# A change to a kernel

A Trainium2 kernel in Tile. Each change is traced through the code before it is run; then its result is given, and at the end why.

## The inputs

From the reference program:

~~~python
D_MODEL = 2048
BATCH = 1
SEQ = 512
DEPTH = 1
HEAD_DIM = 128
N_HEADS = D_MODEL // HEAD_DIM
DIFF_HEADS = N_HEADS // 4
FOX_HEADS = (N_HEADS - DIFF_HEADS) // 2
SB_HEADS = N_HEADS - DIFF_HEADS - FOX_HEADS
DIFF_QK_DIM = HEAD_DIM // 2
FOX_W = FOX_HEADS * HEAD_DIM
SB_W = SB_HEADS * HEAD_DIM
DIFF_W = DIFF_HEADS * HEAD_DIM
DIFF_QK_W = DIFF_HEADS * 2 * DIFF_QK_DIM
MIX_W = FOX_W + SB_W + DIFF_W
SPLIT_SIZES = (FOX_W, FOX_W, FOX_W, FOX_W,
               SB_W, SB_W, SB_W, SB_W,
               DIFF_QK_W, DIFF_QK_W, DIFF_W, DIFF_W,
               FOX_HEADS)
VALUE_COLS = (False, False, True, False,
              False, False, True, False,
              False, False, True, False,
              False)
IN_W = sum(SPLIT_SIZES)
Q_BLOCK = 128
DEEPNORM_ALPHA = (2 * DEPTH) ** 0.25
DEEPNORM_BETA = (8 * DEPTH) ** -0.25
LN_EPS = 1e-5
SUBLN_EPS = 1e-5
NEG_INF = -1e30
kernel_name = "hybrid_fox_stickbreak_diffattn_deepnorm"
def setup_inputs(seed: int = 0) -> dict:
    key = jax.random.key(seed)
    ks = jax.random.split(key, 8)
    x = jax.random.normal(ks[0], (BATCH, SEQ, D_MODEL), jnp.float32)
    col_scale = jnp.concatenate([
        jnp.full((n,), DEEPNORM_BETA if is_v else 1.0, jnp.float32)
        for n, is_v in zip(SPLIT_SIZES, VALUE_COLS)])
    w_in = jax.random.normal(ks[1], (DEPTH, D_MODEL, IN_W), jnp.float32) * (D_MODEL ** -0.5) * col_scale
    b_f = jax.random.uniform(ks[2], (DEPTH, FOX_HEADS), jnp.float32, 1.0, 5.0)
    diff_lambda = 0.1 * jax.random.normal(ks[3], (DEPTH, 4, DIFF_QK_DIM), jnp.float32)
    diff_subln_g = 1.0 + 0.02 * jax.random.normal(ks[4], (DEPTH, HEAD_DIM), jnp.float32)
    w_out = jax.random.normal(ks[5], (DEPTH, MIX_W, D_MODEL), jnp.float32) * (MIX_W ** -0.5) * DEEPNORM_BETA
    ln_g = 1.0 + 0.02 * jax.random.normal(ks[6], (DEPTH, D_MODEL), jnp.float32)
    ln_b = 0.02 * jax.random.normal(ks[7], (DEPTH, D_MODEL), jnp.float32)
    return {"x": x, "w_in": w_in, "b_f": b_f, "diff_lambda": diff_lambda,
            "diff_subln_g": diff_subln_g, "w_out": w_out, "ln_g": ln_g, "ln_b": ln_b}
def setup_inputs(seed=0):
    import zlib
    import numpy as np
    out = dict(_drawn_inputs(seed))
    spreads = {}
    factors = {'b_f': 26.68, 'diff_lambda': 8.0, 'diff_subln_g': 32.197, 'ln_g': 7.761, 'ln_b': 7.89}
    for name, (base, spread) in spreads.items():
        noise = np.random.default_rng([zlib.crc32(name.encode()), seed]).standard_normal(out[name].shape)
        drawn = base * np.exp(spread * noise) if base else spread * noise
        out[name] = __import__('jax').numpy.asarray(drawn.astype(out[name].dtype))
    for name, factor in factors.items():
        out[name] = (out[name] * factor).astype(out[name].dtype)
    return out
~~~

## The kernel

This version passes the check below. Parts that the changes do not touch are left out, as marked.

~~~python
import math
from contextlib import ExitStack
import concourse.bass as bass
import concourse.tile as tile
from concourse import mybir
from concourse._compat import with_exitstack
from concourse.masks import make_identity
F32 = mybir.dt.float32
F32R = mybir.dt.float32r
AF = mybir.ActivationFunctionType
ALU = mybir.AluOpType
AX = mybir.AxisListType
P = 128
S = 512
D = 2048
NT = S // P
NK = D // P
KC = 2
HD = 128
NF, NS, ND = 6, 6, 4
FW, SW, DW = NF * HD, NS * HD, ND * HD
O_FQ, O_FK, O_FV, O_FG = 0, FW, 2 * FW, 3 * FW
O_SQ = 4 * FW
O_SK, O_SV, O_SG = O_SQ + SW, O_SQ + 2 * SW, O_SQ + 3 * SW
O_DQ = O_SQ + 4 * SW
O_DK, O_DV, O_DG = O_DQ + DW, O_DQ + 2 * DW, O_DQ + 3 * DW
O_FF = O_DQ + 4 * DW
BIG = 1.0e30
ALPHA = 2.0 ** 0.25
LAM_INIT = 0.8 - 0.6 * math.exp(-0.3 * 0)
LN_EPS = 1e-5
SUB_EPS = 1e-5
PSUM = bass.MemoryType.PSUM
ORDER = list(range(NF, NF + NS + ND)) + list(range(NF))
def head_cols(h):
    if h < NF:
        base, w, j = 0, FW, h
    elif h < NF + NS:
        base, w, j = O_SQ, SW, h - NF
    else:
        base, w, j = O_DQ, DW, h - NF - NS
    return tuple(base + i * w + j * HD for i in range(4))
def runs(cols):
    out = []
    for i, c in enumerate(cols):
        if out and out[-1][1] + out[-1][2] == c:
            out[-1][2] += HD
        else:
            out.append([i * HD, c, HD])
    return out
SJ = (1, 2, 3)
CJ = tuple(j for j in range(NK // 4) if j not in SJ)
NRES = 3
AHEAD = 2
T0 = 32
TU = 16
PAIRS = [(ORDER[2 * p], ORDER[2 * p + 1]) for p in range(NK // 2)]
SEVEN = (1, 5, 7, 6, 2, 4, 3)
BANK = {1: ("a", 0), 6: ("a", 1), 5: ("b", 0), 7: ("b", 1), 2: ("c", 0), 4: ("c", 1), 3: ("d", 0)}
H2 = S // 2
XTAGS = ["t", "ptl", "e", "pth", "ptl", "e", "ptl", "e"]
SECOND = [60] * 7 + [55]
@with_exitstack
def trunk(ctx, tc, x, xt, w_first, w_in, w_ff, b_f, lam_p, subln_g, w_out, ln_g, ln_b, out):
    nc = tc.nc
    V, A, G, T = nc.vector, nc.scalar, nc.gpsimd, nc.tensor
    xf = x[0]
    of = out[0]
    const = ctx.enter_context(tc.tile_pool(name="const", bufs=1))
    wpool = ctx.enter_context(tc.tile_pool(name="wpool", bufs=2))
    kx = ctx.enter_context(tc.tile_pool(name="kx", bufs=1))
    dram = ctx.enter_context(tc.tile_pool(name="dram", bufs=1, space=bass.MemoryType.DRAM))
    ps_p = ctx.enter_context(tc.tile_pool(name="ps_p", bufs=1, space=PSUM))
    ps_a = ctx.enter_context(tc.tile_pool(name="ps_a", bufs=1, space=PSUM))
    def psL(name):
        return ps_a.tile([P, 512], F32, tag="L", bufs=2, name=name)
    def psT(name):
        return ps_a.tile([P, 512], F32, tag="T", bufs=1, name=name)
    def psO(name):
        return ps_a.tile([P, 512], F32, tag="O", bufs=1, name=name)
    pin = tc.keep_in_program_order
    def mm(ps, lhs, rhs, start, stop):
        pin(T.matmul(ps, lhs, rhs, start=start, stop=stop))
    def transpose(dst, src, idt):
        pin(T.transpose(dst, src, idt))
    def mm3(ps, ah, al, bh, bl, first, last, part=None):
        if part in (None, 0):
            mm(ps, ah, bh, first, False)
        if part in (None, 1):
            mm(ps, ah, bl, False, False)
        if part in (None, 2):
            mm(ps, al, bh, False, last)
    def low(lo, src, hi):
        V.tensor_tensor(out=lo, in0=src, in1=hi.bitcast(F32), op=ALU.subtract)
    def split(hi, lo, src, scale=None):
        if scale is None:
            A.copy(hi, src)
            low(lo, src, hi)
        else:
            A.activation(hi, src, AF.Copy, scale=scale)
            V.scalar_tensor_tensor(out=lo, in0=src, scalar=scale, in1=hi.bitcast(F32),
                                   op0=ALU.mult, op1=ALU.subtract)
    NJ = NK // KC
    NU = 4 * len(PAIRS)
    chunks = [("f", 0, j) for j in range(NJ)]
    chunks += [("u", u, j) for u in range(2, NU) for j in SJ + CJ]
    N_OUT = len(chunks)
    chunks += [("o", g, j) for g in range(4) for j in range(NJ)]
    ready = {}
    RES = N_OUT + 3 * NJ + NRES
    def raw_tile(name, shape):
        return wpool.tile(shape, F32, tag="raw", bufs=3, name=name)
    def part_tiles(name, shape, tag="t4"):
        return tuple(wpool.tile(shape, F32R, tag=f"{tag}{s}", bufs=2, name=f"w{s}{name}") for s in "hl")
    def load_chunk(n):
        kind, g, j = chunks[n]
        if kind == "u":
            raw = raw_tile(f"raw{n}", [P, 4, 256])
            nc.sync.dma_start(raw, w_in[g - 2, j])
            if j in SJ:
                ready[n] = seven(n, raw)
            else:
                parts = part_tiles(n, [P, 4, 256])
                split(*parts, raw)
                ready[n] = [tuple(t[:, k] for t in parts) for k in range(4)]
            return
        raw = raw_tile(f"raw{n}", [P, KC, 512])
        if kind == "f":
            nc.sync.dma_start(raw, w_first[j])
        else:
            nc.sync.dma_start(raw, w_out[g, j])
        if n >= RES or n % 3 == 2:
            ready[n] = []
            for k in range(KC):
                if n < RES:
                    hi, lo = part_tiles(f"{n}_{k}", [P, 512], "t2")
                elif slots_left:
                    hi, lo = kx_pair(slots_left.pop(0), [P, 512], f"w{n}_{k}")
                else:
                    hi, lo = [fin.tile([P, 512], F32R, name=f"w{n}_{k}{s}") for s in "hl"]
                ready[n].append((hi, lo))
                pin(A.copy(hi, raw[:, k]))
                pin(V.tensor_tensor(out=lo, in0=raw[:, k], in1=hi.bitcast(F32), op=ALU.subtract))
        else:
            parts = part_tiles(n, [P, KC, 512])
            split(*parts, raw)
            ready[n] = [tuple(t[:, k] for t in parts) for k in range(KC)]
    def seven(n, raw):
        b21, b22 = raw[:, 2:4, :P], raw[:, 2:4, P:]
        t = wpool.tile([P, 4, 2, P], F32, tag="t", bufs=1, name=f"t{n}")
        V.tensor_tensor(out=t[:, 0:2], in0=raw[:, :, P:].rearrange("p (b k) c -> p b k c", b=2),
                        in1=raw[:, 0:2].rearrange("p k (b c) -> p b k c", b=2), op=ALU.subtract)
        V.tensor_tensor(out=t[:, 2], in0=b22, in1=t[:, 0], op=ALU.subtract)
        V.tensor_tensor(out=t[:, 3], in0=b21, in1=t[:, 2], op=ALU.subtract)
        fa = part_tiles(f"a{n}", [P, 4, P], "t2")
        split(*fa, raw[:, :, :P])
        ft = part_tiles(f"t{n}", [P, 4, 2, P])
        split(*ft, t)
        fd = part_tiles(f"d{n}", [P, 2, P], "t1")
        split(*fd, b22)
        return {1: [f[:, 0:2] for f in fa], 2: [f[:, 2:4] for f in fa], 3: fd,
                5: [f[:, 0] for f in ft], 7: [f[:, 1] for f in ft],
                6: [f[:, 2] for f in ft], 4: [f[:, 3] for f in ft]}
    def load_late(dst, src):
        pin(nc.sync.dma_start(dst, src))
    events = {}
    clock = [0]
    def at_unit(u, fn):
        events.setdefault(u, []).append(fn)
    def tick():
        for fn in events.pop(clock[0], ()):
            fn()
        clock[0] += 1
    def load_ahead(n):
        if n + AHEAD < len(chunks) and n + AHEAD not in ready:
            load_chunk(n + AHEAD)
    ident = const.tile([P, P], F32, name="ident")
    make_identity(nc, ident)
    ones32 = const.tile([P, P], F32, name="ones32")
    V.memset(ones32, 1.0)
    warm = psO("warm")
    def warm_up(n):
        for _ in range(n):
            mm(warm[:, :P], ones32, ones32, True, True)
    warm_up(5)
    onesr = const.tile([P, P], F32R, name="onesr")
    V.tensor_copy(onesr, ones32)
    xh, xl = {}, {}
    xa, xb, xs = {}, {}, {}
    slots = []
    def x_slot(name):
        tags = (f"h{len(slots)}", f"l{len(slots)}")
        slots.append(tags)
        return tags
    def kx_pair(tags, shape, name):
        return tuple(kx.tile(shape, F32R, tag=t, name=f"{name}{s}") for t, s in zip(tags, "hl"))
    for j in SJ + CJ:
        if j in SJ:
            xa[j] = kx_pair(x_slot(j), [P, 2, H2], f"xa{j}")
        for kt in range(4 * j + (2 if j in SJ else 0), 4 * j + 4):
            xh[kt], xl[kt] = kx_pair(x_slot(j), [P, S], f"x{kt}")
        if j in SJ:
            xs[j] = [kx_pair(x_slot(j), [P, 2, H2], f"xs{j}_{s}") for s in range(4)]
    def x_parts(kt):
        j, i = divmod(kt, 4)
        if kt in xh:
            return [(slice(0, S), xh[kt], xl[kt])]
        return [(slice(0, H2), xa[j][0][:, i], xa[j][1][:, i]),
                (slice(H2, S), xb[j][0][:, i], xb[j][1][:, i])]
    slots_left = slots[NK:]
    mh, ml = {}, {}
    mixd = dram.tile([NK, P, S], F32, name="mixd")
    cd = dram.tile([NF, S], F32, name="cd")
    with ExitStack() as actx:
        at = actx.enter_context(tc.tile_pool(name="at", bufs=1))
        def wk(name, dt=F32):
            return at.tile([P, S], dt, tag="wk", bufs=7, name=name)
        def st(name):
            return at.tile([P, 1], F32, tag="st", bufs=24, name=name)
        xraw = {}
        for i, j in enumerate(SJ):
            xb[j] = tuple(at.tile([P, 2, H2], F32R, tag=t, bufs=b, name=f"xb{j}{s}")
                          for s, (t, b) in zip("hl", ((("g0", 1), ("g1", 1)), (("mx", 2), ("mx", 2)), (("vh0", 1), ("vl0", 1)))[i]))
        def load_x(n):
            pool = wpool if XTAGS[n] == "t" else at
            xraw[n] = pool.tile([P, 2, S], F32, tag=XTAGS[n], bufs=1, name=f"xr{n}")
            if n > 0:
                nc.sync.dma_start(xraw[n], xt[n])
        def split_x(n, ks=(0, 1)):
            j, i = divmod(n, 2)
            for k in ks:
                for cs, hi, lo in x_parts(4 * j + 2 * k + i):
                    split(hi, lo, xraw[n][:, k, cs])
        def x_sums(n):
            j, i = divmod(n, 2)
            r = xraw.pop(n)
            a11, a21, a12, a22 = r[:, 0, :H2], r[:, 0, H2:], r[:, 1, :H2], r[:, 1, H2:]
            s = wpool.tile([P, 4, H2], F32, tag="t", bufs=1, name=f"s{n}")
            G.tensor_tensor(out=s[:, 0], in0=a21, in1=a22, op=ALU.add)
            G.tensor_tensor(out=s[:, 1], in0=a11, in1=a21, op=ALU.subtract)
            G.tensor_tensor(out=s[:, 2], in0=s[:, 0], in1=a11, op=ALU.subtract)
            G.tensor_tensor(out=s[:, 3], in0=a12, in1=s[:, 2], op=ALU.subtract)
            for m in range(4):
                split(xs[j][m][0][:, i], xs[j][m][1][:, i], s[:, m])
        lam = const.tile([P, 1], F32, name="lam")
        g8 = const.tile([P, 1], F32, name="g8")
        def constants():
            lp = const.tile([P, 4, 64], F32, name="lp")
            load_late(lp, lam_p[0].rearrange("a b -> (a b)").partition_broadcast(P))
            lpp = const.tile([P, 2, 64], F32, name="lpp")
            V.tensor_mul(lpp, lp[:, 0::2, :], lp[:, 1::2, :])
            ls = const.tile([P, 2], F32, name="ls")
            V.tensor_reduce(out=ls, in_=lpp, op=ALU.add, axis=AX.X)
            le = const.tile([P, 2], F32, name="le")
            A.activation(le, ls, AF.Exp)
            V.tensor_sub(lam, le[:, 0:1], le[:, 1:2])
            V.tensor_scalar_add(lam, lam, LAM_INIT)
            load_late(g8, subln_g.rearrange("a d -> d a"))
            V.tensor_scalar_mul(g8, g8, 1.0 - LAM_INIT)
        ncq = const.tile([P, NT, NF], F32, name="ncq")
        ff = {}
        def ff_start():
            wf = at.tile([P, NK, NF], F32, name="wf")
            load_late(wf, w_ff)
            bfc = at.tile([NF, 1], F32, name="bfc")
            load_late(bfc, b_f.rearrange("a h -> h a"))
            wfs = at.tile([P, NK, 32 + NF], F32R, tag="pth", bufs=1, name="wfs")
            wz = at.tile([P, NK // 2, 32 + NF], F32, tag="wk", bufs=7, name="wz")
            V.memset(wz, 0.0)
            for i in range(2):
                V.tensor_copy(wfs[:, i * NK // 2:(i + 1) * NK // 2], wz)
            split(wfs[:, :, :NF], wfs[:, :, 32:], wf)
            ff.update(w=wfs, b=bfc)
        def ff_products(k0):
            wfs = ff["w"]
            if k0 == 0:
                ff["ps"] = psO("ffps")
            ps = ff["ps"]
            for kt in ff["order"][k0:k0 + 4]:
                for cs, hi, lo in x_parts(kt):
                    first = kt == ff["order"][0]
                    if first:
# ... lines 283 to 302 left out
        def ff_end():
            c = ff["c"]
            pc = psT("cqps")
            for i in range(NT):
                transpose(pc[:, i * NF:(i + 1) * NF], c[:, i * P:(i + 1) * P], ident[:NF, :NF])
            A.activation(ncq.rearrange("p i h -> p (i h)"), pc[:, :NT * NF], AF.Copy, scale=-1.0)
        qs, ks, vt, mixed = {}, {}, {}, {}
        def evac_qk(h, is_q, src):
            fox, sb = h < NF, NF <= h < NF + NS
            scale = HD ** -0.5 if sb else (-(HD ** -0.5) if fox else -((HD // 2) ** -0.5))
            if not (fox or sb):
                evac_diff(h, is_q, src, scale)
                return
            d, nm = (qs, "q") if is_q else (ks, "k")
            hi = at.tile([P, S], F32R, tag=f"{nm}h", name=f"{nm}h{h}")
            lo = at.tile([P, S], F32R, tag=f"{nm}l", name=f"{nm}l{h}")
            split(hi, lo, src, scale if is_q else None)
            d[h] = (hi, lo)
        def evac_diff(h, is_q, ps, scale):
            top, bot = slice(0, 64), slice(64, P)
            if is_q:
                a = at.tile([P, S], F32R, tag="qh", name=f"qa{h}")
                b = at.tile([P, S], F32R, tag="ql", name=f"qb{h}")
                for tl, hr, lr in ((a, top, bot), (b, bot, top)):
                    A.activation(tl[hr], ps[hr], AF.Copy, scale=scale)
                    V.scalar_tensor_tensor(out=tl[lr], in0=ps[hr], scalar=scale,
                                           in1=tl[hr].bitcast(F32), op0=ALU.mult, op1=ALU.subtract)
                qs[h] = (a, b)
            else:
                a = at.tile([P, S], F32R, tag="kh", name=f"ka{h}")
                b = at.tile([P, S], F32R, tag="kx", name=f"kb{h}")
                lo = at.tile([P, S], F32R, tag="kl", name=f"kl{h}")
                for tl, hr, lr in ((a, top, bot), (b, bot, top)):
                    A.copy(tl[hr], ps[hr])
                    V.tensor_tensor(out=lo[hr], in0=ps[hr], in1=tl[hr].bitcast(F32), op=ALU.subtract)
                for tl, hr, lr in ((a, top, bot), (b, bot, top)):
                    V.tensor_copy(tl[lr], tl[hr].bitcast(F32))
                ks[h] = (a, b, lo)
        def qk_tile(is_q, h):
            return at.tile([P, S], F32, tag="qc" if is_q else "kc", name=f"{'q' if is_q else 'k'}c{h}")
        def evac_later(p, is_q, src):
            at_unit(64 * p + SECOND[p] - (4 if is_q else 3), lambda: evac_qk(PAIRS[p][1], is_q, src))
        def evac_v(h, s, c):
            pt = psL(f"vp{h}")
            for kb in range(NT):
                transpose(pt[:, kb * P:(kb + 1) * P], c[:, kb * P:(kb + 1) * P], ident)
            hi = at.tile([P, NT, HD], F32R, tag=f"vh{s}", name=f"vh{h}")
            lo = at.tile([P, NT, HD], F32R, tag=f"vl{s}", name=f"vl{h}")
            split(hi, lo, pt.rearrange("p (kb d) -> p kb d", d=HD))
            vt[h] = (hi, lo)
        def silu(h, c):
            e = wk(f"ge{h}")
            A.activation(e, c, AF.Abs)
            A.activation(e, e, AF.Exp, scale=-1.0)
            A.activation(e, e, AF.Ln, bias=1.0)
            V.scalar_tensor_tensor(out=e, in0=c, scalar=0.0, in1=e, op0=ALU.min, op1=ALU.subtract)
            A.activation(e, e, AF.Exp)
            G.tensor_tensor(out=c, in0=c, in1=e, op=ALU.mult)
            gt[h] = c
            if h in mixed:
                gate(h)
        gt = {}
        def gate(h):
            mx = mixed[h]
            kt = ORDER.index(h)
            if kt < NK - 2:
                G.tensor_tensor(out=mx, in0=mx, in1=gt[h], op=ALU.mult)
                nc.sync.dma_start(mixd[kt], mx)
            else:
                V.tensor_mul(mx, mx, gt[h])
                into_slot(kt, mx)
        def into_slot(kt, src):
            mh[kt], ml[kt] = kx_pair(slots[kt], [P, S], f"m{kt}")
            split(mh[kt], ml[kt], src)
        def load_mix(kt):
            mr = wk(f"mr{kt}")
            nc.scalar.dma_start(mr, mixd[kt])
            into_slot(kt, mr)
        pt_of, o_of = {}, {}
        def qk_block(ps, h, i):
            n = (i + 1) * P
            bs = slice(i * P, (i + 1) * P)
            (qh, ql), (kh, kl) = qs[h], ks[h]
            mm3(ps[:, :n], qh[:, bs], ql[:, bs], kh[:, :n], kl[:, :n], True, True)
        def qk_diff(ps, h, i):
            n = (i + 1) * P
            bs = slice(i * P, (i + 1) * P)
            for c in range(2):
                mm(ps[c][:, :n], qs[h][c][:, bs], ks[h][c][:, :n], True, False)
            for c in range(2):
                rows = slice(64 * c, 64 * c + 64)
                mm(ps[c][:, :n], qs[h][c][rows, bs], ks[h][2][rows, :n], False, True)
        def softmax_exp(ps, dt_, i, nm):
            n = (i + 1) * P
            u = wk(f"u{nm}")
            m = st(f"m{nm}")
            V.tensor_tensor_reduce(out=u[:, :n], in0=ps[:, :n], in1=dt_, op0=ALU.add, op1=ALU.min,
                                   scale=1.0, scalar=3.0e38, accum_out=m)
            sm = st(f"s{nm}")
            A.activation(u[:, :n], u[:, :n], AF.Exp, bias=m, scale=-1.0, accum_out=sm)
            r = st(f"r{nm}")
            V.reciprocal(r, sm)
            return u, r
        def fox_weights(h, i, aux):
            n = (i + 1) * P
            nm = f"{h}_{i}"
            if i == 0:
                aux["cb"] = at.tile([P, S], F32, tag="cb", bufs=1, name=f"cb{h}")
# ... lines 411 to 442 left out
        def diff_weights(h, i, aux):
            n = (i + 1) * P
            if i == 0:
                slope = 2.0 ** (-8.0 * (h - NF - NS + 1) / ND)
                eb = aux["eb"] = at.tile([P, S], F32, tag="cb", bufs=1, name=f"eb{h}")
# ... lines 448 to 461 left out
        def transpose_w(h, i, w):
            if i % 2 == 0:
                pt_of[h] = (at.tile([P, NT, H2], F32R, tag="pth", bufs=1, name=f"pth{h}_{i}"),
                            at.tile([P, NT, H2], F32R, tag="ptl", bufs=1, name=f"ptl{h}_{i}"))
            pth, ptl = pt_of[h]
            pt = psT(f"pt{h}_{i}")
            for kb in range(i + 1):
                transpose(pt[:, kb * P:(kb + 1) * P], w[:, kb * P:(kb + 1) * P], ident)
            src = pt[:, :(i + 1) * P].rearrange("p (kb q) -> p kb q", q=P)
            q = slice(i % 2 * P, (i % 2 + 1) * P)
            split(pth[:, :i + 1, q], ptl[:, :i + 1, q], src)
        def weighted_v(h, half):
            if half == 0:
                o_of[h] = psO(f"o{h}")
            o = o_of[h]
            pth, ptl = pt_of[h]
            vh, vl = vt[h]
            n = 2 * half + 2
            for kb in range(n):
                q0 = P if kb == n - 1 else 0
                mm3(o[:, half * H2 + q0:(half + 1) * H2], vh[:, kb], vl[:, kb],
                    pth[:, kb, q0:], ptl[:, kb, q0:], half == 0 and kb == 0, half == 1 and kb == n - 1)
        def head_out(h, aux):
            o = o_of[h]
            mx = at.tile([P, S], F32, tag="mx", bufs=2, name=f"mx{h}")
            A.copy(mx, o)
            if not NF + NS <= h:
                mixed[h] = mx
                if h in gt:
                    gate(h)
                return
            sq = wk(f"sq{h}")
            A.activation(sq, o, AF.Square)
            sqh, sql = wk(f"sqh{h}", F32R), wk(f"sql{h}", F32R)
            split(sqh, sql, sq)
            aux.update(mx=mx, sq=(sqh, sql))
        def sub_norm(h, aux):
            ss = psO(f"ss{h}")
# ... lines 500 to 510 left out
        def rsqrt(v, y, t):
            A.activation(y, v, AF.Ln)
            A.activation(y, y, AF.Exp, scale=-0.5)
            V.tensor_mul(t, y, y)
            V.scalar_tensor_tensor(out=t, in0=t, scalar=-0.5, in1=v, op0=ALU.mult, op1=ALU.mult)
            V.scalar_tensor_tensor(out=y, in0=t, scalar=1.5, in1=y, op0=ALU.add, op1=ALU.mult)
# ... lines 517 to 519 left out
            def scores(i):
                ws[i] = weights(h, i, aux)
# ... lines 522 to 536 left out
        ready[0] = [part_tiles(f"0_{k}", [P, 512], "t2") for k in range(KC)]
# ... lines 538 to 541 left out
        for k in range(KC):
            split_x(0, (k,))
            hi, lo = ready[0][k]
            V.tensor_copy(hi, first[:, k])
            V.tensor_tensor(out=lo, in0=first[:, k], in1=hi.bitcast(F32), op=ALU.subtract)
        warm_up(5)
        load_x(1)
        load_chunk(1)
        load_x(2)
        split_x(1)
        for n in range(3, NJ):
            at_unit(max(1, 4 * n - 11), lambda n=n: load_x(n))
        for n in range(2, NJ):
            at_unit(4 * n - 6, lambda n=n: split_x(n))
        for n in range(NJ):
            if n // 2 in SJ:
                at_unit(4 * n + 1, lambda n=n: x_sums(n))
        at_unit(40, constants)
        at_unit(24, ff_start)
        for k0 in range(0, NK, 4):
            at_unit(T0 + 1 + k0 // 2, lambda k0=k0: ff_products(k0))
        at_unit(T0 + 20, ff_end)
        def bank(u, b):
            return ps_p.tile([P, 512], F32, tag=f"pj{b}", name=f"p{u}{b}")
        acc = [bank(0, b) for b in "abcd"]
        def product(n, k, c, part=None):
            kt = n // 2 * 4 + n % 2 + 2 * k
            hi, lo = ready[n][k]
            ps = slice(c * P, (c + 1) * P)
            for cs, bh, bl in x_parts(kt):
                mm3(acc[c][:, cs], hi[:, ps], lo[:, ps], bh, bl, kt == 0 and cs.start == 0,
                    kt == NK - 1 and cs.stop == S, part)
        for n in range(NJ):
            if n == 0:
                load_chunk(AHEAD)
                for k in range(KC):
                    for part in range(3):
                        for c in range(4):
                            if k == KC - 1 and part == 2:
                                tick()
                            product(n, k, c, part)
            for c in range(4) if n > 0 else ():
                if c == 0:
                    load_ahead(n)
                tick()
                for k in range(KC):
                    product(n, k, c)
                if n == NJ - 1:
                    if c % 2 == 0:
                        evac_qk(PAIRS[0][0], c < 2, acc[c])
                    else:
                        cc = qk_tile(c < 2, PAIRS[0][1])
                        A.copy(cc, acc[c])
                        evac_later(0, c < 2, cc)
            del ready[n]
        n = NJ
        for u in range(2, NU):
            pair, kind = PAIRS[u // 4], u % 4
            pb = {}
            for pos, j in enumerate(SJ + CJ):
                load_ahead(n)
                wp = ready[n]
                if j in SJ:
                    xp = {1: xa[j], 5: xs[j][0], 7: xs[j][1], 6: xs[j][2], 3: xs[j][3]}
                    for m, pr in enumerate(SEVEN):
                        if m % 2 == 0:
                            tick()
                        b, half = BANK[pr]
                        if b not in pb:
                            pb[b] = bank(u, b)
                        dst = pb[b][:, half * H2:(half + 1) * H2]
                        for i in range(2):
                            if pr in xp:
                                bh, bl = xp[pr][0][:, i], xp[pr][1][:, i]
                            else:
                                kt, cs = 4 * j + 2 + i, slice(0, H2) if pr == 2 else slice(H2, S)
                                bh, bl = xh[kt][:, cs], xl[kt][:, cs]
                            mm3(dst, wp[pr][0][:, i], wp[pr][1][:, i], bh, bl,
                                pos == 0 and i == 0 and half == 0,
                                j == SJ[-1] and i == 1 and b in "ab" and half == 1)
                    if j == SJ[-1]:
                        e = at.tile([P, 4, H2], F32, tag="e", name=f"e{u}")
                        A.copy(e[:, 0:3:2], pb["a"].rearrange("p (b t) -> p b t", b=2))
                        V.tensor_tensor(out=e[:, 2], in0=e[:, 0], in1=e[:, 2], op=ALU.add)
                        V.tensor_tensor(out=e[:, 1:4:2], in0=e[:, 2:3].to_broadcast([P, 2, H2]),
                                        in1=pb["b"].rearrange("p (b t) -> p b t", b=2), op=ALU.add)
                        V.tensor_tensor(out=e[:, 2], in0=e[:, 1], in1=pb["b"][:, H2:], op=ALU.add)
                else:
                    for c in range(2):
                        for k in range(4):
                            if k % 2 == 0:
                                tick()
                            kt = 4 * j + k
                            ps = slice(c * P, (c + 1) * P)
                            acc, hi, lo = pb["cd"[c]], wp[k][0][:, ps], wp[k][1][:, ps]
                            if c == 1 and j == CJ[0] and k == 0:
                                for ts in (slice(0, H2), slice(H2, S)):
                                    mm(acc[:, ts], hi, xh[kt][:, ts], False, False)
                                mm3(acc, hi, lo, xh[kt], xl[kt], False, False, 1)
                                mm3(acc, hi, lo, xh[kt], xl[kt], False, False, 2)
                            else:
                                mm3(acc, hi, lo, xh[kt], xl[kt], False, j == CJ[-1] and k == 3)
                        if j == CJ[-1]:
                            h = pair[c]
                            cc = (at.tile([P, S], F32, tag=f"g{c}", name=f"g{h}") if kind == 3
                                  else qk_tile(kind == 0, h) if kind < 2 and c == 1
                                  else wk(f"c{u}_{c}"))
                            V.tensor_tensor(out=cc.rearrange("p (b t) -> p b t", b=2),
                                            in0=e[:, 0:4:3] if c == 0 else e[:, 1:3],
                                            in1=pb["cd"[c]].rearrange("p (b t) -> p b t", b=2), op=ALU.add)
                            if kind < 2 and c == 0:
                                evac_qk(h, kind == 0, cc)
                            elif kind < 2:
                                evac_later(u // 4, kind == 0, cc)
                            elif kind == 2:
                                at_unit(clock[0] + 2 + c, lambda h=h, c=c, cc=cc: evac_v(h, c, cc))
                            else:
                                at_unit(clock[0] + 2 + 3 * c, lambda h=h, cc=cc: silu(h, cc))
                del ready[n]
                n += 1
                if u == NU - 1 and pos < 2:
                    for kt in range(7 * pos, 7 * pos + 7):
                        load_mix(kt)
        def out_product(n, k, kt, t, c0, ps):
            ts = slice(t * P, (t + 1) * P)
            cs = slice(c0, c0 + ps.shape[-1])
            hi, lo = ready[n][k]
            mm3(ps, mh[kt][:, ts], ml[kt][:, ts], hi[:, cs], lo[:, cs], kt == 0, kt == NK - 1)
        def out_chunk(g, j, acc, last):
            n = N_OUT + g * NJ + j
            load_ahead(n)
            for t in range(NT):
                tick()
                for k in range(KC):
                    out_product(n, k, j * KC + k, t, 0, acc[t])
                if last is not None and j == NJ - 1:
                    last(t)
            del ready[n]
# ... lines 680 to 685 left out
    fin = ctx.enter_context(tc.tile_pool(name="fin", bufs=1))
    yt = []
    for t in range(NT):
        y = fin.tile([P, D], F32, name=f"y{t}")
# ... lines 690 to 693 left out
    gb = fin.tile([P, D], F32, name="gb")
    pin(nc.scalar.dma_start(gb, ln_g[0].partition_broadcast(P)))
    epsc = fin.tile([P, 1], F32, name="epsc")
    V.memset(epsc, LN_EPS)
    bb = fin.tile([P, D], F32, name="bb")
    pin(nc.scalar.dma_start(bb, ln_b[0].partition_broadcast(P)))
    stt = [fin.tile([P, 8, 6], F32, name=f"stt{t}") for t in range(NT)]
    def y_evac(t, c, ps):
        n = ps.shape[-1]
        ysl = yt[t][:, c * 256:c * 256 + n]
        V.scalar_tensor_tensor(out=ysl, in0=ysl, scalar=ALPHA, in1=ps, op0=ALU.mult, op1=ALU.add)
        for i in range(n // 256):
            V.bn_stats(out=stt[t][:, c + i, :], in_=ysl[:, i * 256:(i + 1) * 256])
    def layer_norm(t):
        y = yt[t]
        mv = fin.tile([P, 2], F32, name=f"mv{t}")
        V.bn_aggr(out=mv, in_=stt[t])
        v = fin.tile([P, 1], F32, name=f"lv{t}")
        V.tensor_scalar_add(v, mv[:, 1:2], LN_EPS)
        r = fin.tile([P, 1], F32, name=f"lr{t}")
        tt = fin.tile([P, 1], F32, name=f"lt{t}")
        nm_ = fin.tile([P, 1], F32, name=f"ln{t}")
        cut = (0, 512, 1024, 1280, 1536, 1792, D) if t == NT - 1 else (0, 512, 1024, 1536, D)
        on_v = 4 if t == NT - 1 else 2
        cols = [slice(c0, c1) for c0, c1 in zip(cut, cut[1:])]
        def centre(cs):
            pin(V.scalar_tensor_tensor(out=y[:, cs], in0=y[:, cs], scalar=mv[:, 0:1], in1=gb[:, cs],
                                       op0=ALU.subtract, op1=ALU.mult))
        A.activation(r, mv[:, 1:2], AF.Ln, bias=epsc)
        A.activation(r, r, AF.Exp, scale=-0.5)
        centre(cols[0])
        pin(V.scalar_tensor_tensor(out=tt, in0=r, scalar=r, in1=v, op0=ALU.mult, op1=ALU.mult))
        pin(V.scalar_tensor_tensor(out=r, in0=tt, scalar=-3.0, in1=r, op0=ALU.add, op1=ALU.mult))
        pin(V.scalar_tensor_tensor(out=nm_, in0=mv[:, 0:1], scalar=-1.0, in1=r,
                                   op0=ALU.mult, op1=ALU.mult))
        for cs in cols[on_v:]:
# ... lines 730 to 732 left out
        for cs in cols[:on_v]:
# ... lines 734 to 737 left out
        for cs in cols:
            nc.sync.dma_start(of[t * P:(t + 1) * P, cs], y[:, cs])
    def spare(g):
        return [psL(f"o{g}_0"), psL(f"o{g}_1"), psT(f"o{g}_2"), psO(f"o{g}_3")]
# ... lines 742 to 744 left out
        acc = spare(g) if g == 1 else [bank(f"o{g}", b) for b in "abcd"]
# ... lines 746 to 749 left out
    acc = [[(0, a)] for a in spare(g)]
# ... lines 751 to 764 left out
        for c0, ps in acc[t]:
# ... lines 766 to 770 left out
_INS = ["x", "x_t", "w_first", "w_in", "w_ff", "b_f", "diff_lambda", "diff_subln_g", "w_out", "ln_g", "ln_b"]
_OUTS = [((1, S, D), "float32")]
# ... lines 773 to 787 left out
def kernel(**inputs):
# ... lines 789 to 796 left out
    for name in _INS:
        a = _np.ascontiguousarray(inputs[name])
        arrays[f"in_{name}_dram"] = a
        args.append(nc.dram_tensor(f"in_{name}_dram", a.shape, _mybir.dt.from_np(a.dtype), kind="ExternalInput").ap())
    for i, (shape, dtype) in enumerate(_OUTS):
        dt = _mybir.dt.from_np(_np.dtype(dtype))
        args.append(nc.dram_tensor(f"out_{i}_dram", shape, dt, kind="ExternalOutput").ap())
# ... lines 804 to 808 left out
~~~

## The check

Each version is built for the chip and then run in the instruction-level simulator with its race detector on. The run must end, and the outputs must be finite and agree with the reference within bounds. A version can fail by a data race, a semaphore race, a deadlock, NaN or inf, wrong values, a read of memory that it has not written, or a refusal by the build. The simulator fills memory that was never written with NaN and refuses most reads of bytes that still belong to an earlier tile. Tile gives a tile its slot at its first write; tiles of one tag take their slots in the order in which the code first writes them, while other ready work may be reordered; a deadlock over slots is found when the kernel is built.

## Change 1, to the kernel above

~~~diff
--- before.py
+++ after.py
@@ -48,17 +48,14 @@
         else:
             out.append([i * HD, c, HD])
     return out
-SJ = (1, 2, 3)
-CJ = tuple(j for j in range(NK // 4) if j not in SJ)
 NRES = 3
 AHEAD = 2
 T0 = 32
 TU = 16
 PAIRS = [(ORDER[2 * p], ORDER[2 * p + 1]) for p in range(NK // 2)]
-SEVEN = (1, 5, 7, 6, 2, 4, 3)
+SEVEN = (1, 6, 5, 7, 2, 4, 3)
 BANK = {1: ("a", 0), 6: ("a", 1), 5: ("b", 0), 7: ("b", 1), 2: ("c", 0), 4: ("c", 1), 3: ("d", 0)}
 H2 = S // 2
-XTAGS = ["t", "ptl", "e", "pth", "ptl", "e", "ptl", "e"]
 SECOND = [60] * 7 + [55]
 @with_exitstack
 def trunk(ctx, tc, x, xt, w_first, w_in, w_ff, b_f, lam_p, subln_g, w_out, ln_g, ln_b, out):
@@ -103,7 +100,7 @@
     NJ = NK // KC
     NU = 4 * len(PAIRS)
     chunks = [("f", 0, j) for j in range(NJ)]
-    chunks += [("u", u, j) for u in range(2, NU) for j in SJ + CJ]
+    chunks += [("u", u, j) for u in range(2, NU) for j in range(NK // 4)]
     N_OUT = len(chunks)
     chunks += [("o", g, j) for g in range(4) for j in range(NJ)]
     ready = {}
@@ -117,12 +114,7 @@
         if kind == "u":
             raw = raw_tile(f"raw{n}", [P, 4, 256])
             nc.sync.dma_start(raw, w_in[g - 2, j])
-            if j in SJ:
-                ready[n] = seven(n, raw)
-            else:
-                parts = part_tiles(n, [P, 4, 256])
-                split(*parts, raw)
-                ready[n] = [tuple(t[:, k] for t in parts) for k in range(4)]
+            ready[n] = seven(n, raw)
             return
         raw = raw_tile(f"raw{n}", [P, KC, 512])
         if kind == "f":
@@ -146,21 +138,20 @@
             split(*parts, raw)
             ready[n] = [tuple(t[:, k] for t in parts) for k in range(KC)]
     def seven(n, raw):
-        b21, b22 = raw[:, 2:4, :P], raw[:, 2:4, P:]
-        t = wpool.tile([P, 4, 2, P], F32, tag="t", bufs=1, name=f"t{n}")
-        V.tensor_tensor(out=t[:, 0:2], in0=raw[:, :, P:].rearrange("p (b k) c -> p b k c", b=2),
-                        in1=raw[:, 0:2].rearrange("p k (b c) -> p b k c", b=2), op=ALU.subtract)
-        V.tensor_tensor(out=t[:, 2], in0=b22, in1=t[:, 0], op=ALU.subtract)
-        V.tensor_tensor(out=t[:, 3], in0=b21, in1=t[:, 2], op=ALU.subtract)
         fa = part_tiles(f"a{n}", [P, 4, P], "t2")
         split(*fa, raw[:, :, :P])
-        ft = part_tiles(f"t{n}", [P, 4, 2, P])
-        split(*ft, t)
         fd = part_tiles(f"d{n}", [P, 2, P], "t1")
-        split(*fd, b22)
+        split(*fd, raw[:, 2:4, P:])
+        V.tensor_tensor(out=raw[:, 0:2].rearrange("p k (b c) -> p k b c", b=2),
+                        in0=raw[:, :, P:].rearrange("p (b k) c -> p k b c", b=2),
+                        in1=raw[:, 0:2].rearrange("p k (b c) -> p k b c", b=2), op=ALU.subtract)
+        V.tensor_tensor(out=raw[:, 2:4, P:], in0=raw[:, 2:4, P:], in1=raw[:, 0:2, :P], op=ALU.subtract)
+        V.tensor_tensor(out=raw[:, 2:4, :P], in0=raw[:, 2:4, :P], in1=raw[:, 2:4, P:], op=ALU.subtract)
+        ft = part_tiles(f"t{n}", [P, 4, 256])
+        split(*ft, raw)
         return {1: [f[:, 0:2] for f in fa], 2: [f[:, 2:4] for f in fa], 3: fd,
-                5: [f[:, 0] for f in ft], 7: [f[:, 1] for f in ft],
-                6: [f[:, 2] for f in ft], 4: [f[:, 3] for f in ft]}
+                5: [f[:, 0:2, :P] for f in ft], 7: [f[:, 0:2, P:] for f in ft],
+                6: [f[:, 2:4, P:] for f in ft], 4: [f[:, 2:4, :P] for f in ft]}
     def load_late(dst, src):
         pin(nc.sync.dma_start(dst, src))
     events = {}
@@ -194,13 +185,11 @@
         return tags
     def kx_pair(tags, shape, name):
         return tuple(kx.tile(shape, F32R, tag=t, name=f"{name}{s}") for t, s in zip(tags, "hl"))
-    for j in SJ + CJ:
-        if j in SJ:
-            xa[j] = kx_pair(x_slot(j), [P, 2, H2], f"xa{j}")
-        for kt in range(4 * j + (2 if j in SJ else 0), 4 * j + 4):
+    for j in range(NK // 4):
+        xa[j] = kx_pair(x_slot(j), [P, 2, H2], f"xa{j}")
+        for kt in (4 * j + 2, 4 * j + 3):
             xh[kt], xl[kt] = kx_pair(x_slot(j), [P, S], f"x{kt}")
-        if j in SJ:
-            xs[j] = [kx_pair(x_slot(j), [P, 2, H2], f"xs{j}_{s}") for s in range(4)]
+        xs[j] = [kx_pair(x_slot(j), [P, 2, H2], f"xs{j}_{s}") for s in range(4)]
     def x_parts(kt):
         j, i = divmod(kt, 4)
         if kt in xh:
@@ -211,6 +200,7 @@
     mh, ml = {}, {}
     mixd = dram.tile([NK, P, S], F32, name="mixd")
     cd = dram.tile([NF, S], F32, name="cd")
+    qkd = dram.tile([2 * len(PAIRS), P, S], F32, name="qkd")
     with ExitStack() as actx:
         at = actx.enter_context(tc.tile_pool(name="at", bufs=1))
         def wk(name, dt=F32):
@@ -218,12 +208,11 @@
         def st(name):
             return at.tile([P, 1], F32, tag="st", bufs=24, name=name)
         xraw = {}
-        for i, j in enumerate(SJ):
-            xb[j] = tuple(at.tile([P, 2, H2], F32R, tag=t, bufs=b, name=f"xb{j}{s}")
-                          for s, (t, b) in zip("hl", ((("g0", 1), ("g1", 1)), (("mx", 2), ("mx", 2)), (("vh0", 1), ("vl0", 1)))[i]))
+        for j in range(NK // 4):
+            tags = (("g0", "g1"), ("qh", "ql"), ("vh0", "vl0"), ("vh1", "vl1"))[j]
+            xb[j] = tuple(at.tile([P, 2, H2], F32R, tag=tag, name=f"xb{j}{s}") for s, tag in zip("hl", tags))
         def load_x(n):
-            pool = wpool if XTAGS[n] == "t" else at
-            xraw[n] = pool.tile([P, 2, S], F32, tag=XTAGS[n], bufs=1, name=f"xr{n}")
+            xraw[n] = at.tile([P, 2, S], F32, tag=("ptl", "pth")[n % 2], bufs=1, name=f"xr{n}")
             if n > 0:
                 nc.sync.dma_start(xraw[n], xt[n])
         def split_x(n, ks=(0, 1)):
@@ -235,7 +224,7 @@
             j, i = divmod(n, 2)
             r = xraw.pop(n)
             a11, a21, a12, a22 = r[:, 0, :H2], r[:, 0, H2:], r[:, 1, :H2], r[:, 1, H2:]
-            s = wpool.tile([P, 4, H2], F32, tag="t", bufs=1, name=f"s{n}")
+            s = raw_tile(f"s{n}", [P, 4, H2])
             G.tensor_tensor(out=s[:, 0], in0=a21, in1=a22, op=ALU.add)
             G.tensor_tensor(out=s[:, 1], in0=a11, in1=a21, op=ALU.subtract)
             G.tensor_tensor(out=s[:, 2], in0=s[:, 0], in1=a11, op=ALU.subtract)
@@ -245,9 +234,9 @@
         lam = const.tile([P, 1], F32, name="lam")
         g8 = const.tile([P, 1], F32, name="g8")
         def constants():
-            lp = const.tile([P, 4, 64], F32, name="lp")
+            lp = wk("lp")[:, :256].rearrange("p (a b) -> p a b", a=4)
             load_late(lp, lam_p[0].rearrange("a b -> (a b)").partition_broadcast(P))
-            lpp = const.tile([P, 2, 64], F32, name="lpp")
+            lpp = wk("lpp")[:, :128].rearrange("p (a b) -> p a b", a=2)
             V.tensor_mul(lpp, lp[:, 0::2, :], lp[:, 1::2, :])
             ls = const.tile([P, 2], F32, name="ls")
             V.tensor_reduce(out=ls, in_=lpp, op=ALU.add, axis=AX.X)
@@ -260,11 +249,11 @@
         ncq = const.tile([P, NT, NF], F32, name="ncq")
         ff = {}
         def ff_start():
-            wf = at.tile([P, NK, NF], F32, name="wf")
+            wf = wk("wf")[:, :NK * NF].rearrange("p (a b) -> p a b", a=NK)
             load_late(wf, w_ff)
             bfc = at.tile([NF, 1], F32, name="bfc")
             load_late(bfc, b_f.rearrange("a h -> h a"))
-            wfs = at.tile([P, NK, 32 + NF], F32R, tag="pth", bufs=1, name="wfs")
+            wfs = at.tile([P, NK, 32 + NF], F32R, tag="e", bufs=1, name="wfs")
             wz = at.tile([P, NK // 2, 32 + NF], F32, tag="wk", bufs=7, name="wz")
             V.memset(wz, 0.0)
             for i in range(2):
@@ -338,10 +327,15 @@
                 for tl, hr, lr in ((a, top, bot), (b, bot, top)):
                     V.tensor_copy(tl[lr], tl[hr].bitcast(F32))
                 ks[h] = (a, b, lo)
-        def qk_tile(is_q, h):
-            return at.tile([P, S], F32, tag="qc" if is_q else "kc", name=f"{'q' if is_q else 'k'}c{h}")
         def evac_later(p, is_q, src):
-            at_unit(64 * p + SECOND[p] - (4 if is_q else 3), lambda: evac_qk(PAIRS[p][1], is_q, src))
+            i, u = 0 if is_q else 1, 64 * p + SECOND[p] - (4 if is_q else 3)
+            nc.gpsimd.dma_start(qkd[2 * p + i], src)
+            back = {}
+            def load():
+                back[0] = wk(f"{'qk'[i]}c{p}")
+                nc.gpsimd.dma_start(back[0], qkd[2 * p + i])
+            at_unit(u - 5, load)
+            at_unit(u, lambda: evac_qk(PAIRS[p][1], is_q, back[0]))
         def evac_v(h, s, c):
             pt = psL(f"vp{h}")
             for kb in range(NT):
@@ -483,7 +477,7 @@
                     pth[:, kb, q0:], ptl[:, kb, q0:], half == 0 and kb == 0, half == 1 and kb == n - 1)
         def head_out(h, aux):
             o = o_of[h]
-            mx = at.tile([P, S], F32, tag="mx", bufs=2, name=f"mx{h}")
+            mx = at.tile([P, S], F32, tag="mx", name=f"mx{h}")
             A.copy(mx, o)
             if not NF + NS <= h:
                 mixed[h] = mx
@@ -550,12 +544,11 @@
         load_x(2)
         split_x(1)
         for n in range(3, NJ):
-            at_unit(max(1, 4 * n - 11), lambda n=n: load_x(n))
+            at_unit(4 * n - 8, lambda n=n: load_x(n))
         for n in range(2, NJ):
             at_unit(4 * n - 6, lambda n=n: split_x(n))
         for n in range(NJ):
-            if n // 2 in SJ:
-                at_unit(4 * n + 1, lambda n=n: x_sums(n))
+            at_unit(max(1, 4 * n - 1), lambda n=n: x_sums(n))
         at_unit(40, constants)
         at_unit(24, ff_start)
         for k0 in range(0, NK, 4):
@@ -590,77 +583,74 @@
                     if c % 2 == 0:
                         evac_qk(PAIRS[0][0], c < 2, acc[c])
                     else:
-                        cc = qk_tile(c < 2, PAIRS[0][1])
+                        cc = wk(f"{'q' if c < 2 else 'k'}r")
                         A.copy(cc, acc[c])
                         evac_later(0, c < 2, cc)
             del ready[n]
+        part = {}
+        def combine(u, pr, pb):
+            pair, kind = PAIRS[u // 4], u % 4
+            if pr == 6:
+                e = part["e"] = at.tile([P, 3, H2], F32, tag="e", name=f"e{u}")
+                A.copy(e[:, 0:3:2], pb["a"].rearrange("p (b t) -> p b t", b=2))
+                V.tensor_tensor(out=e[:, 2], in0=e[:, 0], in1=e[:, 2], op=ALU.add)
+                return
+            if pr not in (7, 4, 3):
+                return
+            e = part["e"]
+            if pr == 7:
+                for c in range(2):
+                    part[c] = (at.tile([P, S], F32, tag=f"g{c}", name=f"g{pair[c]}") if kind == 3
+                               else wk(f"c{u}_{c}"))
+                V.tensor_tensor(out=e[:, 1:3], in0=e[:, 2:3].to_broadcast([P, 2, H2]),
+                                in1=pb["b"].rearrange("p (b t) -> p b t", b=2), op=ALU.add)
+                V.tensor_tensor(out=part[1][:, H2:], in0=e[:, 1], in1=pb["b"][:, H2:], op=ALU.add)
+                return
+            if pr == 4:
+                c = 0
+                V.tensor_tensor(out=part[0].rearrange("p (b t) -> p b t", b=2), in0=e[:, 0:3:2],
+                                in1=pb["c"].rearrange("p (b t) -> p b t", b=2), op=ALU.add)
+            else:
+                c = 1
+                V.tensor_tensor(out=part[1][:, :H2], in0=e[:, 1], in1=pb["d"][:, :H2], op=ALU.add)
+            h, cc = pair[c], part[c]
+            if kind < 2 and c == 0:
+                evac_qk(h, kind == 0, cc)
+            elif kind < 2:
+                evac_later(u // 4, kind == 0, cc)
+            elif kind == 2:
+                at_unit(clock[0] + 2 + c, lambda h=h, c=c, cc=cc: evac_v(h, c, cc))
+            else:
+                at_unit(clock[0] + 2 + 3 * c, lambda h=h, cc=cc: silu(h, cc))
         n = NJ
         for u in range(2, NU):
-            pair, kind = PAIRS[u // 4], u % 4
             pb = {}
-            for pos, j in enumerate(SJ + CJ):
+            for j in range(NK // 4):
                 load_ahead(n)
                 wp = ready[n]
-                if j in SJ:
-                    xp = {1: xa[j], 5: xs[j][0], 7: xs[j][1], 6: xs[j][2], 3: xs[j][3]}
-                    for m, pr in enumerate(SEVEN):
-                        if m % 2 == 0:
-                            tick()
-                        b, half = BANK[pr]
-                        if b not in pb:
-                            pb[b] = bank(u, b)
-                        dst = pb[b][:, half * H2:(half + 1) * H2]
-                        for i in range(2):
-                            if pr in xp:
-                                bh, bl = xp[pr][0][:, i], xp[pr][1][:, i]
-                            else:
-                                kt, cs = 4 * j + 2 + i, slice(0, H2) if pr == 2 else slice(H2, S)
-                                bh, bl = xh[kt][:, cs], xl[kt][:, cs]
-                            mm3(dst, wp[pr][0][:, i], wp[pr][1][:, i], bh, bl,
-                                pos == 0 and i == 0 and half == 0,
-                                j == SJ[-1] and i == 1 and b in "ab" and half == 1)
-                    if j == SJ[-1]:
-                        e = at.tile([P, 4, H2], F32, tag="e", name=f"e{u}")
-                        A.copy(e[:, 0:3:2], pb["a"].rearrange("p (b t) -> p b t", b=2))
-                        V.tensor_tensor(out=e[:, 2], in0=e[:, 0], in1=e[:, 2], op=ALU.add)
-                        V.tensor_tensor(out=e[:, 1:4:2], in0=e[:, 2:3].to_broadcast([P, 2, H2]),
-                                        in1=pb["b"].rearrange("p (b t) -> p b t", b=2), op=ALU.add)
-                        V.tensor_tensor(out=e[:, 2], in0=e[:, 1], in1=pb["b"][:, H2:], op=ALU.add)
-                else:
-                    for c in range(2):
-                        for k in range(4):
-                            if k % 2 == 0:
-                                tick()
-                            kt = 4 * j + k
-                            ps = slice(c * P, (c + 1) * P)
-                            acc, hi, lo = pb["cd"[c]], wp[k][0][:, ps], wp[k][1][:, ps]
-                            if c == 1 and j == CJ[0] and k == 0:
-                                for ts in (slice(0, H2), slice(H2, S)):
-                                    mm(acc[:, ts], hi, xh[kt][:, ts], False, False)
-                                mm3(acc, hi, lo, xh[kt], xl[kt], False, False, 1)
-                                mm3(acc, hi, lo, xh[kt], xl[kt], False, False, 2)
-                            else:
-                                mm3(acc, hi, lo, xh[kt], xl[kt], False, j == CJ[-1] and k == 3)
-                        if j == CJ[-1]:
-                            h = pair[c]
-                            cc = (at.tile([P, S], F32, tag=f"g{c}", name=f"g{h}") if kind == 3
-                                  else qk_tile(kind == 0, h) if kind < 2 and c == 1
-                                  else wk(f"c{u}_{c}"))
-                            V.tensor_tensor(out=cc.rearrange("p (b t) -> p b t", b=2),
-                                            in0=e[:, 0:4:3] if c == 0 else e[:, 1:3],
-                                            in1=pb["cd"[c]].rearrange("p (b t) -> p b t", b=2), op=ALU.add)
-                            if kind < 2 and c == 0:
-                                evac_qk(h, kind == 0, cc)
-                            elif kind < 2:
-                                evac_later(u // 4, kind == 0, cc)
-                            elif kind == 2:
-                                at_unit(clock[0] + 2 + c, lambda h=h, c=c, cc=cc: evac_v(h, c, cc))
-                            else:
-                                at_unit(clock[0] + 2 + 3 * c, lambda h=h, cc=cc: silu(h, cc))
+                xp = {1: xa[j], 5: xs[j][0], 7: xs[j][1], 6: xs[j][2], 3: xs[j][3]}
+                for m, pr in enumerate(SEVEN):
+                    if m % 2 == 0:
+                        tick()
+                    b, half = BANK[pr]
+                    if b not in pb:
+                        pb[b] = bank(u, b)
+                    dst = pb[b][:, half * H2:(half + 1) * H2]
+                    for i in range(2):
+                        if pr in xp:
+                            bh, bl = xp[pr][0][:, i], xp[pr][1][:, i]
+                        else:
+                            kt, cs = 4 * j + 2 + i, slice(0, H2) if pr == 2 else slice(H2, S)
+                            bh, bl = xh[kt][:, cs], xl[kt][:, cs]
+                        mm3(dst, wp[pr][0][:, i], wp[pr][1][:, i], bh, bl,
+                            j == 0 and i == 0 and half == 0,
+                            j == NK // 4 - 1 and i == 1 and (half == 1 or pr == 3))
+                    if j == NK // 4 - 1:
+                        combine(u, pr, pb)
                 del ready[n]
                 n += 1
-                if u == NU - 1 and pos < 2:
-                    for kt in range(7 * pos, 7 * pos + 7):
+                if u == NU - 1 and j < 2:
+                    for kt in range(7 * j, 7 * j + 7):
                         load_mix(kt)
         def out_product(n, k, kt, t, c0, ps):
             ts = slice(t * P, (t + 1) * P)
~~~

### Trace

1. The hunks, in order.
 - `SJ`, `CJ`, `XTAGS` go; `SEVEN` becomes `(1, 6, 5, 7, 2, 4, 3)`.
 - `chunks` runs over `range(NK // 4)`; every "u" chunk goes through `seven`.
 - `seven` forms its differences in place in `raw`; `wpool` tag "t" goes.
 - `xa`, `xh`, `xs` are made for all four `j`: 28 `kx` slot pairs instead of 25.
 - `qkd` is a new DRAM tile.
 - `xb[j]` takes tags `g0/g1`, `qh/ql`, `vh0/vl0`, `vh1/vl1`.
 - `load_x` alternates `ptl` and `pth`; `x_sums` takes a "raw" slot.
 - `lp`, `lpp`, `wf` are views of "wk" tiles; `wfs` moves from `pth` to `e`.
 - `evac_later` goes through DRAM; `qc` and `kc` go; `mx` has one buffer.
 - Event units for `load_x` and `x_sums` move.
 - `combine` evacuates banks in parts; `e` shrinks to `[P, 3, H2]`.

2. Space. `kx` grows by 3 pairs of 2 x 2048 bytes, 12288. Removed: "t" 4096, `lp` 1024, `lpp` 512, `wf` 384, `qc` and `kc` 4096, one `mx` 2048, `e` 4096 to 3072, 1024. That is 13184, so the attention phase shrinks by 896 bytes. In the last phase `const` 1760, `kx` 114688, `wpool` 40960 and the printed `fin` tiles (four `y` 32768, `gb` and `bb` 16384, about 1440 small) make 208000 bytes, against about 212992 usable by the Trainium skill's SBUF page. Five resident chunks need 10 pairs and `slots[16:]` now holds 12, so no weight pair falls into `fin`. It fits on the printed lines.

3. `seven` in place. The first subtract writes `raw[k, b*128+c]` from `raw[2b+k, 128+c]` minus itself. For `b=0` it reads `raw[k, 128+c]`, which the `b=1` pass overwrites afterwards in the order `k b c`. Then `raw[2:4, P:]` becomes b22 minus the first difference and `raw[2:4, :P]` becomes b21 minus that. `fa` and `fd` are split from the original values, earlier in the code. The returned slices match 5, 7, 6 and 4.

4. `combine` against the old sums. Pr 6: `e0` = pr 1, `e2` = pr 1 + pr 6. Pr 7: `e1` = `e2` + pr 5 and `e2` becomes `e2` + pr 7; `part[1][:, H2:]` = `e1` + pr 7. Pr 4 adds bank c to `e0, e2`, formerly `e0, e3`. Pr 3 adds bank d to `e1`. The values agree. On bank a, only pr 1 with `i == 0` starts, and pr 6 finds its columns' bits cleared, which the Trainium skill's PSUM page says makes the write an overwrite.

5. `load_x` rotation. `load_x(2)` takes `ptl` from `xr0`, yet `x_sums(0)` reads `xr0` at unit 1, later in the code. Does that lock? The `xt` load is not pinned, and `x_sums(0)` needs only `xr0` and a raw slot. The four ticks of `n == 0` run units 0 to 3, so `x_sums(0)` and `x_sums(1)` come there; `split_x(2)`, at unit 2, follows. Middle trip: `x_sums(3)` at 11, `load_x(5)` at 12. Last: `x_sums(5)` at 19, `load_x(7)` at 20, `split_x(7)` at 22, `x_sums(7)` at 27. No cycle is found.

6. `wfs` in `e`: written from unit 24, read by `ff_products` at units 33, 35, 37, 39. The first `e2` is written at j = 3, after tick 44, so those reads precede it.

7. `xb` tags. Who reads `xb[1]`, now in `qh` and `ql`? `x_parts` returns it for every kt not in `xh`: for j = 1, kt 4 and 5. First readers: `product` at n = 2 and 3. Second readers: `ff_products`, through `for cs, hi, lo in x_parts(kt)` over `ff["order"]`. The construction of `ff["order"]` and the body of that loop are left out; four slices of four (k0 = 0, 4, 8, 12) make 16 entries, and a contraction over D needs all 16 kts, so 4 and 5 appear in some slice. The earliest slice is at unit `T0 + 1` = 33.

8. Next writer of `qh`. At n = 7, c = 0, unit 28: `evac_qk(PAIRS[0][0], c < 2, acc[c])`. `PAIRS[0]` is (6, 7), and head 6 is a stick-breaking head, so `hi` is a tile of tag `qh` and `lo` of `ql`, each with the pool's one buffer. `A.activation(hi, src, AF.Copy, scale=scale)` is its first write. It needs the slot of `xb[1]`, which is released only after all accessors, the `ff_products` matmuls included.

9. Does anything ahead of `ff_products` need that evacuation? `acc[0]` is `bank(0, "a")`, tag `pja`, `bufs=1`, and head 6's split is its reader. At u = 2 the clock is 32 (4 ticks for each of 8 chunks). `tick()` at j = 0, m = 0 runs events 32; then pr 1 calls `bank(u, "a")` and issues `mm3` into it, then pr 6 likewise. Only the tick at m = 2 runs events 33, the first `ff_products`. So the first matmul into `p2a` must wait for `acc[0]` to be released.

10. Can the scheduler pull `ff_products` forward? `mm` is `pin(T.matmul(...))` with `pin = tc.keep_in_program_order`; bank a's matmul of u = 2 stays ahead of later pinned matmuls. The cycle: the `p2a` matmul waits for head 6's split out of `acc[0]`; the split waits for the `qh` slot; `xb[1]` waits for its `ff_products` reads; those stand behind the `p2a` matmul on TensorE. Whichever slice holds kt 4 and 5, all four are later than unit 32.

11. Contrast with the old tags, to test the finding. `g0/g1` are next written by u = 3's gate; `mx` by `head_out`; `vh0/vl0` by `evac_v` after u = 2. All come after unit 39, so the old `xb` tiles outlived the ff reads harmlessly. Of the new tags, `vh1/vl1` are next written after u = 2 too. Only `qh/ql` is taken at unit 28.

12. Remaining places. `evac_later` stores `src` to `qkd` and loads it back 5 units before use; Tile tracks that dependency, and slot `2*p + i` is distinct for each. With `mx` at one buffer, `gate` frees it once gt is ready. `lp`, `lpp` and `wf` are written before their reads. Nothing here is met sooner than the cycle in step 10, since slots are settled at build.

13. Weighing. No refusal or memory fault shows on the printed lines. The slot cycle through `qh`, bank `pja` and the pinned TensorE order holds on every schedule, its one unseen support being that `ff_products` reads all 16 k-tiles through `mm`. The forecast is a deadlock over slots, found at build.

Verdict before the run: it deadlocks (chance of passing: 7 in 100).

### Result

The version deadlocked.

~~~text
DeadlockException: Deadlock detected!
Tile eb13_5292 (needed by I-5293, InstIota from kernel.py::442) is waiting for a slot of tag 'cb' of pool 'at' (bufs=1); all of that tag's slots are held by eb12_4727.
Tile wha10_749 (needed by I-751, InstTensorCopy from kernel.py::94) is waiting for a slot of tag 't2h' of pool 'wpool' (bufs=2); all of that tag's slots are held by wha8_605, wha9_682.
Tile whd10_753 (needed by I-755, InstTensorCopy from kernel.py::94) is waiting for a slot of tag 't1h' of pool 'wpool' (bufs=2); all of that tag's slots are held by whd8_609, whd9_686.
Tile qh6_706 (needed by I-708, InstActivation from kernel.py::97) is waiting for a slot of tag 'qh' of pool 'at' (bufs=1); all of that tag's slots are held by xb1h_151.
Tile p2a_764 (needed by I-765, InstMatmult from kernel.py::80) is waiting for a slot of tag 'pja' of pool 'ps_p' (bufs=1); all of that tag's slots are held by p0a_202.
Tile raw13_1040 (needed by I-1041, InstDMACopy from kernel.py::116) is waiting for a slot of tag 'raw' of pool 'wpool' (bufs=3); all of that tag's slots are held by raw10_747, raw11_844, raw12_946.
If the tiles on a line above must be live at the same time, raise bufs= for their tag or give some of them another tag.
  line 794, in kernel: with _tile.TileContext(nc, schedule_with_timeline_sim=True) as tc:
~~~

## Trying a fix

Steps 8 to 10 found this cycle: `qh6_706` lacks the `qh` slot held by `xb1h_151`, and `p2a_764` lacks `pja`, held by `p0a_202`. Of `tags`, only the `qh`/`ql` pair is at fault; `xb[1]` needs slots unclaimed through unit 39, such as `kx` and `mx`.

~~~diff
--- before.py
+++ after.py
@@ -210,5 +210,5 @@
         xraw = {}
         for j in range(NK // 4):
-            tags = (("g0", "g1"), ("qh", "ql"), ("vh0", "vl0"), ("vh1", "vl1"))[j]
+            tags = (("g0", "g1"), ("kx", "mx"), ("vh0", "vl0"), ("vh1", "vl1"))[j]
             xb[j] = tuple(at.tile([P, 2, H2], F32R, tag=tag, name=f"xb{j}{s}") for s, tag in zip("hl", tags))
         def load_x(n):
~~~

On the printed lines `kx` is next written by `evac_diff` for head 12, in pair 3, and `mx` by `head_out` of head 6, after the `vt` it needs; both follow unit 39. Head 6's q can then leave bank a. All these tiles take 2048 bytes per partition, so space is unchanged. The risk is a later cycle hidden so far, over `wk` or the single `mx` buffer; passing is likelier than not. Chance of passing: 74 in 100.

The patched version passed the check.

The run confirms that moving `xb[1]` to `("kx", "mx")` cures the deadlock in the check; it was not run on a chip. The patch gives up no part of the change and adds no order to the matmuls. Both tags stay occupied until `ff_products` has read kt 4 and 5, at unit 39 at the latest. On the printed lines their next writers come later; that no left-out line writes them sooner rests on the pass. The later cycle over `wk` or `mx` that the forecast feared did not appear. The printed lines show no other place to mend.

## Why change 1 failed

A slot with one buffer is freed only after its tile's last reader, so the next writer of its tag must not be something that this reader waits for. The code sets the conditions: the pool `at` has `bufs=1`, and `pin` keeps the TensorE order. In the first kernel, `g0`, `g1`, `mx`, `vh0` and `vl0` were next written after unit 39, which is what protected its `xb` tiles.

On a chip. The build stops while the instructions are being ordered, so no program exists and nothing reaches a chip.

The trace in hindsight. The forecast was right. Steps 8 to 10 decided it. Step 5 is false in "`split_x(2)`, at unit 2, follows": `x_sums(0)` is at unit 1 but `x_sums(1)` at unit 3, so `split_x(2)` lies between them; nothing hangs on it. Step 7 is not exact in "First readers": `low`, in `split_x(2)` and `split_x(3)`, reads the high tile of `xb[1]` before `product` does; nothing hangs on that either. The space sums recount to 13184, 12288 and 208000. Step 7 rested on the left-out body of `ff_products`; the message, with `xb[1]` still held, supports it. The pass of the patched version, which keeps them, settles the doubts about the in-place `seven`, the `ptl`/`pth` rotation, `wfs` in `e` and the single `mx` buffer for that check. No second fault showed.

To carry over. When a long-lived tile is moved onto a one-buffer tag, find the tile's last reader and the tag's next writer, and check whether that writer must finish before the reader can issue, through PSUM banks and pinned engine order included.
